# A change to a kernel

A Trainium2 kernel in raw Bass. Each change is traced through the code before it is run; then its result is given, and at the end why.

## The inputs

From the reference program:

~~~python
D_MODEL = 1024
BATCH = 1
SEQ = 256
DEPTH = 2
N_A_LAYERS = DEPTH // 2
N_B_LAYERS = DEPTH - N_A_LAYERS
PLE_DIM = 256
D_FF = 2816
EPS = 1e-6
N_SUBNORMS = 8
MLSTM_HEADS = 4
MLSTM_DV = D_MODEL // MLSTM_HEADS
MLSTM_DK = MLSTM_DV // 2
MLSTM_CHUNK = 128
MLSTM_QK_W = MLSTM_HEADS * MLSTM_DK
MLSTM_IN = 2 * MLSTM_QK_W + 2 * D_MODEL + 2 * MLSTM_HEADS
DIFF_HEAD_DIM = 64
DIFF_HEADS = D_MODEL // (2 * DIFF_HEAD_DIM)
Q_BLOCK = 128
DEPTH_2 = 1
N_HEADS = 16
HEAD_DIM = 64
ATTN_WIDTH = N_HEADS * HEAD_DIM
MOBA_BLOCK = 256
MOBA_TOPK = 3
MOBA_QBLOCK = 32
SSD_EXPAND = 2
SSD_INNER = SSD_EXPAND * D_MODEL
SSD_HEAD_DIM = 64
SSD_HEADS = SSD_INNER // SSD_HEAD_DIM
SSD_GROUPS = 8
SSD_STATE = 128
SSD_CONV = 4
SSD_CHUNK = 256
SSD_GN = SSD_GROUPS * SSD_STATE
SSD_CONV_CH = SSD_INNER + 2 * SSD_GN
PEER_HEADS = 8
PEER_NKEYS = 128
PEER_EXPERTS = PEER_NKEYS * PEER_NKEYS
PEER_QDIM = 256
PEER_TOPK = 16
PEER_TBLOCK = 128
N_BRANCH = 2
DEPTH_3 = 1
CHUNK = 64
D_RNN = 1280
def setup_inputs(seed=0):
    out = dict(first_inputs(seed))
    for name, value in second_inputs(seed + 1).items():
        if name != "x":
            out[name + "_2"] = value
    for name, value in third_inputs(seed + 2).items():
        if name != "x":
            out[name + "_3"] = value
    return out
def setup_inputs(seed=0):
    import zlib
    import numpy as np
    out = dict(_drawn_inputs(seed))
    spreads = {}
    factors = {'norm1_g_2': 6.719,
     'q_norm_g_2': 8.0,
     'k_norm_g_2': 8.0,
     'conv_b_2': 7.612,
     'd_skip_2': 28.792,
     'ssd_norm_g_2': 8.0,
     'norm2_g_2': 8.0,
     'w_peer_q_2': 3.027,
     'peer_keys1_2': 3.084,
     'peer_keys2_2': 3.102,
     'peer_u_2': 3.336,
     'peer_v_2': 3.048,
     'mix_norm_post_3': 16.594,
     'conv_a_b_3': 4.171,
     'b_rg_a_3': 64.0,
     'b_rg_x_3': 64.0,
     'b_merge_3': 64.0,
     'ffn_norm_post_3': 17.246,
     'conv_f_b_3': 26.649,
     'mix_norm_pre_3': 3.971,
     'ffn_norm_pre_3': 3.968}
    for name, (base, spread) in spreads.items():
        noise = np.random.default_rng([zlib.crc32(name.encode()), seed]).standard_normal(out[name].shape)
        drawn = base * np.exp(spread * noise) if base else spread * noise
        out[name] = jnp.asarray(drawn.astype(out[name].dtype))
    for name, factor in factors.items():
        out[name] = (out[name] * factor).astype(out[name].dtype)
    return out
~~~

## The kernel

This version passes the check below. Parts that the changes do not touch are left out, as marked.

~~~python
import math
from contextlib import ExitStack
import numpy as np
import concourse.bass as bass
from concourse import mybir
F32 = mybir.dt.float32
F32R = mybir.dt.float32r
BF16 = mybir.dt.bfloat16
U32 = mybir.dt.uint32
ALU = mybir.AluOpType
ACT = mybir.ActivationFunctionType
AX = mybir.AxisListType
# ... lines 13 to 17 left out
SELECTED = 72
# ... lines 19 to 38 left out
    def __init__(self, sem, at, known, step=1):
        self.sem, self.at, self.known, self.step, self.n, self.fresh = sem, at, known, step, 0, set()
    def mark(self, name=None):
        self.n += self.step
        if name is not None:
            if name in self.fresh:
                raise ValueError(f"{self.sem.name}: {name} twice")
            self.fresh.add(name)
            self.at[name] = self.n
        return self.sem, self.step
    def need(self, name):
        return self.sem, self.at[name] if self.known else self.at.get(name, 0)
    def last(self):
        return self.sem, self.n
class Banks:
    def __init__(self, ids, emptied):
        self.ids, self.emptied, self.n, self.turn, self.where = ids, emptied, 0, {}, {}
# ... lines 56 to 61 left out
        self.turn[b] = self.turn.get(b, 0) + 1
        self.where[name] = b, self.turn[b]
        return b
    def of(self, name):
        return self.where[name][0]
    def done(self, name):
        return self.emptied[self.where[name][0]], 1
    def gone(self, name):
        b, turn = self.where[name]
        return self.emptied[b], turn
# ... lines 72 to 74 left out
    def wait_ge(self, sem, value):
        if value > self.seen.get(sem.name, 0):
            self.h.wait_ge(sem, value)
            self.seen[sem.name] = value
# ... lines 79 to 81 left out
        for _ in range(self.steps):
# ... lines 83 to 85 left out
        for _ in range(n):
# ... lines 87 to 100 left out
    for _ in range(wait):
# ... lines 102 to 109 left out
    for _ in range(n):
# ... lines 111 to 114 left out
def bc(ap, shape):
    return ap.broadcast_to(shape)
def weight_chunks(d):
# ... lines 118 to 142 left out
    def gated(w, nf, width):
# ... lines 144 to 215 left out
def groups_of(n):
    def until(m):
        return min(max(m - FIRST_HOT, 0) * 64 // (LAST_HOT - FIRST_HOT), 64)
    return range(until(n), until(n + 1))
def hot_at(n):
# ... lines 221 to 226 stand in the diff
    "vec", "var", "row_sum", "xn_part", "x_sum", "x_var", "xn_low", "x_turned", "hid", "ffn_lo", "out_lo",
    "prob", "part", "chan",
    "act", "square", "x_square", "xn_high", "turn_hi", "hid_hi", "out_hi", "expd", "gated", "beside",
    "pow", "pool",
# ... lines 231 to 234 left out
class Program:
    def __init__(self, nc, d, out, mem, ctx, marks, known):
# ... lines 237 to 242 left out
        self.dma = {n: Signal(sem("dma_" + n), marks.setdefault(n, {}), known, 16) for n in DMAS}
# ... lines 244 to 248 left out
        self.aux = Banks([4, 5, 6, 7], emptied)
        self.left, self.right = Banks([1, 2], emptied), Banks([3, 0], emptied)
        self.late = Banks([3, 0, 1, 2], emptied)
        self.left.turn = self.right.turn = self.late.turn = self.main.turn
        self.full, self.row_read = {}, {}
        self.chunks, self.chunk_at = weight_chunks(d)
        self.pieces = [(c, i) for c, (_, _, ps) in enumerate(self.chunks) for i in range(len(ps))]
        self.last_piece = np.cumsum([len(ps) for _, _, ps in self.chunks]).tolist()
# ... lines 257 to 288 left out
        done = made = -1
        for n in range(len(self.pieces)):
# ... lines 291 to 294 left out
                done += 1
            made = min(done, n + AHEAD if made < 0 else made + (2 if n in down_of or made < n + AHEAD else 1))
# ... lines 297 to 304 stand in the diff
        for c in range(len(self.chunks)):
            free = [r for r in range(NRAW) if r < 2 or not u + SELECTED // 2 <= c < u + 66]
# ... lines 307 to 317 left out
    def ar(self, off, *shape):
        n = int(np.prod(shape))
        v = self.AR[:, off:off + n]
        if len(shape) == 2:
            v = v.rearrange("p (a b) -> p a b", b=shape[1])
        if len(shape) == 3:
            v = v.rearrange("p (a b c) -> p a b c", b=shape[1], c=shape[2])
        return v
# ... lines 326 to 329 left out
        o, _, p = COL[name]
# ... lines 331 to 343 left out
    def next_four(self, key):
        return self.first_after[key] + (9 if key in ("f01", "f11") else 3)
# ... lines 346 to 372 left out
    def decays(self, g):
        return self.ar(8192 + g % 4 * 1536, 4, 384)
    def gb(self, slot):
        return self.AR[:, 28672 + slot * 1024:28672 + (slot + 1) * 1024]
ROW_LOADS = ["f00", "ml", "f01", "p0", "f10", "df", "f11", "p1", "misc", "m3", "f3"]
# ... lines 378 to 391 left out
def tensor_engine(k):
    nc, ps, X, d = k.nc, k.ps, k.X, k.d
    mm, transpose = nc.tensor.matmul, nc.tensor.transpose
    pe, main, aux, s = On(nc.tensor), k.main, k.aux, k.s
    ident, identb, wide_banks = k.ident, k.identb, k.wide_banks
    mkq, mqk = (bc(k.mask[:, o:o + 128].unsqueeze(1), [128, 2, 128]) for o in (0, 128))
    def weights():
        n = pe.cur
        pe.cur += 1
        pe.go_on()
        pe.wait_ge(k.hi_made, n + 1)
        _, hi, lo = k.piece(n)
        return n, hi, lo
# ... lines 405 to 407 left out
        k.full[name] = s["mm"].last()
    def turn_half(key, prev, j, banks=aux, per=4):
# ... lines 410 to 422 left out
    def turned_x(key, banks=(aux, aux), per=4):
        def of(c, j=None, high=False):
            c0 = c - c % per
            if high:
                return [s["turn_hi"].need((key, j, c))]
            return [banks[i].gone((key, i, c0)) if c % per == per - 1 else s["x_turned"].need((key, i, c))
                    for i in ((0, 1) if j is None else (j,))]
        return of
    def turn(key, src, each, n=8, banks=main):
        for c0 in range(0, n, 8):
            cs = range(c0, c0 + 8, 2)
            banks = aux if c0 else banks
            for c in cs:
                b = banks.take(pe, (key, c))
                for j in range(2):
                    pe.wait_ge(*each(c, j))
                    for cc in range(2):
                        ins = transpose(ps[:, b, cc * 256 + j * 128:cc * 256 + j * 128 + 128],
                                        src[:, j, (c + cc) * 128:(c + cc + 1) * 128], ident[:])
                filled((key, c), ins)
    def turned(key, banks=main):
        def of(c):
            if c % 2 == 0:
                return [s["x_turned"].need((key, c))]
            return [(banks if c < 8 else aux).gone((key, c - c % 2))]
# ... lines 448 to 483 left out
    def turn_back(key, n, names, banks=main):
# ... lines 485 to 582 left out
    def small(key, n, M, ready):
        m, hi, lo = weights()
        b = main.take(pe, (key, "small"))
        for g in range(n):
            gs = slice(g * M, g * M + M)
# ... lines 588 to 603 left out
        k.full[key] = k.piece_read, n + 1
# ... lines 605 to 625 left out
    def gated(key, nf, ready, second=None, third=nothing):
# ... lines 627 to 653 left out
        for _ in range(n):
# ... lines 655 to 675 left out
    def mlstm(prev):
# ... lines 677 to 682 left out
        def decays():
            for _ in range(6):
                yield
            b = aux.take(pe, ("ml", "cols"))
            pe.wait_ge(*s["vec"].need("ml.rows"))
            for i, r in enumerate((a_, m_)):
                for j in range(2):
                    ins = transpose(ps[:, b, i * 256 + j * 128:i * 256 + j * 128 + 128],
                                    r[:, j * 128:(j + 1) * 128], ident[:])
            filled(("ml", "cols"), ins)
            yield
            for h in range(5):
                if h < 4:
                    b = aux.take(pe, ("ml", "w", h))
                    sel = bc(ident[:, h:h + 1], [128, 128])
                    mm(ps[:, b, 0:256], sel, nA, start=True, stop=False)
                    mm(ps[:, b, 256:384], sel, nA[:, 128:256], start=False, stop=False)
                    ins = mm(k.diagonal(b), identb[:], mkq, start=False, stop=True)
                    filled(("ml", "w", h), ins)
                    yield
                if h:
                    n = h - 1
                    b = aux.take(pe, ("ml", "p", n))
                    pe.wait_ge(*main.gone(("ml.k", 2)))
                    mm(ps[:, b, 0:256], kT[:, n, 0:128], qT[:, n, :], start=True, stop=True)
                    ins = mm(ps[:, b, 256:384], kT[:, n, 128:256], qT[:, n, 128:256],
                             start=True, stop=True)
                    filled(("ml", "p", n), ins)
                    yield
# ... lines 712 to 779 left out
    def turn_prob(name, D, need, banks=aux):
# ... lines 781 to 876 left out
    def mix2(prev):
# ... lines 878 to 884 left out
        def turn_qk():
            for _ in range(6):
                yield
            for i, z in enumerate((qt, kt)):
                for c in range(0, 8, 2):
                    b = aux.take(pe, ("m2.qk", i, c))
                    pe.wait_ge(*s["part"].need(("m2.qk", i)))
# ... lines 892 to 898 left out
        def score(h):
            q = k.half_q("m2", 6144, h // 2, h % 2)
            b = aux.take(pe, ("m2", "s", h))
            for i, c in ((0, 6), (1, 2), (1, 6)):
                pe.wait_ge(*aux.gone(("m2.qk", i, c)))
            mm(ps[:, b, 0:128], q[:, 0:128], kT[:, h // 2, 0:128], start=True, stop=True)
            ins = mm(ps[:, b, 128:384], q[:, 128:256], kT[:, h // 2, :], start=True, stop=True)
            filled(("m2", "s", h), ins)
        def attention():
            yield from turn_qk()
            yield from attend("m2", score, vv, qt, E_, dT, main.gone(("m2.v", 512, 1)),
# ... lines 910 to 912 left out
        tokens("m2.ga", 1024, X, rx)
        pe.finish()
# ... lines 915 to 932 stand in the diff
            b = aux.take(pe, ("m2.xs", f))
            pe.wait_ge(*s["act"].need(("m2.conv", f)))
            for q in range(2):
                for j in range(2):
                    ins = transpose(ps[:, b, j * 256 + q * 128:j * 256 + q * 128 + 128],
                                    m[:, q, j * 128:(j + 1) * 128], ident[:])
            filled(("m2.xs", f), ins)
# ... lines 940 to 947 left out
            if 4 <= f < 20:
                turn_x(f - 4)
# ... lines 950 to 971 stand in the diff
                    group(n)
                if n >= 2:
                    sums(n - 2)
            done = until
            if k0 == 0:
                bs = [k.left.take(pe, ("m2.gb", s0, j)) for j in range(2)]
            n, hi, lo = weights()
            rows_mm(bs, n, hi, lo, X, k0, 2, 512, k0 == 0, k0 == 6, rx).then_inc(k.piece_read, 1)
# ... lines 980 to 986 stand in the diff
                b = k.late.take(pe, ("m2.o", c))
                for j in range(2):
                    pe.wait_ge(*s["part"].need(("m2.o", s0, j)))
                    for cc in range(2):
                        ins = transpose(ps[:, b, cc * 256 + j * 128:cc * 256 + j * 128 + 128],
                                        mix[:, j, (c + cc) * 128:(c + cc + 1) * 128], ident[:])
# ... lines 993 to 1005 left out
    def peer(prev):
# ... lines 1007 to 1029 left out
        def selected():
            b0, b1 = aux.take(pe, ("pr", "sel", 0)), aux.take(pe, ("pr", "sel", 1))
            pe.wait_ge(*s["vec"].need("pr.sel"))
# ... lines 1033 to 1037 left out
        def weigh(g):
            b = aux.take(pe, ("pr.w", g))
            pe.wait_ge(*s["prob"].need(("pr.hot", g)))
# ... lines 1041 to 1060 left out
    def mix3(prev):
# ... lines 1062 to 1085 left out
        def score(h):
            q = k.half_q("m3", 17536, h // 2, h % 2)
            b = aux.take(pe, ("m3", "s", h))
            sel, less = k.sel[0:96, h:h + 1], k.sel[0:96, 32 + h:33 + h]
            pe.wait_ge(*main.gone(("m3.k", 6)))
            pe.wait_ge(*s["vec"].need("m3.cx"))
            mm(ps[:, b, 0:384], bc(less, [96, 128]), cx, start=True, stop=False)
            for o, n, q0 in ((0, 128, 0), (128, 256, 128)):
                mm(ps[:, b, o:o + n], cx[:, 128 + q0:256 + q0], bc(sel, [96, n]), start=False, stop=False)
                mm(ps[:, b, o:o + n], q[:, q0:q0 + 128], kT[:, h // 2, 0:n], start=False, stop=False)
            ins = mm(k.diagonal(b), identb[:], mqk, start=False, stop=True)
            filled(("m3", "s", h), ins)
# ... lines 1098 to 1143 left out
def sync_engine(k):
    nc, d, dma, s = k.nc, k.d, k.dma, k.s
    sp = On(nc.sync)
    load = nc.sync.dma_start
# ... lines 1148 to 1151 left out
    rows = {k.chunk_at["misc" if key == "misc" else "down " + key]: key for key in ROW_LOADS}
    for c, (shape, src, _) in enumerate(k.chunks):
# ... lines 1154 to 1179 left out
def gpsimd_engine(k):
    nc, d, dma, s = k.nc, k.d, k.dma, k.s
    gp = On(nc.gpsimd)
    load = nc.gpsimd.dma_start
    st, half = k.st, k.half
    def inverse_root(dst, src, need, name):
        gp.wait_ge(*need)
        nc.gpsimd.tensor_tensor(dst, src, half[:, 0:src.shape[1]], ALU.pow).then_inc(*s["pow"].mark(name))
    def lower(n):
        src, hi, lo = k.piece(n)
        gp.wait_ge(k.hi_made, n + 1)
        nc.gpsimd.tensor_tensor(lo, src, hi.bitcast(F32), ALU.subtract).then_inc(k.lo_pool, 1)
# ... lines 1192 to 1204 left out
    def normed(prev):
        for j in range(2):
            gp.wait_ge(*s["xn_low"].need((prev, j)))
            gp.wait_ge(*s["xn_high"].need((prev, j)))
# ... lines 1209 to 1212 left out
    cc = k.ar(18432, 64)
# ... lines 1214 to 1218 left out
    load(k.ar(13312, 2, 256), d["pT"][0]).then_inc(*dma["pin"].mark(0))
# ... lines 1220 to 1231 left out
    load(k.ar(13312, 2, 256), d["pT"][1]).then_inc(*dma["pin"].mark(1))
# ... lines 1233 to 1235 left out
    load(k.ar(10240, 384), d["kpack"][:, 512:896]).then_inc(*dma["dist_in"].mark("dist"))
    sm = k.ar(10624, 128)
    for i in range(2):
# ... lines 1239 to 1286 stand in the diff
    B0 = 88 * 256
    for j in range(2):
        load(k.ar(B0 - 2048 + 1024 * j, 8, 128), d["keys"][j]).then_inc(*dma["keys_in"].mark(j + 1))
    for n in range(1, SELECTED, 2):
        lower(k.u_first + n)
    OA, OB = k.hot()
    ih1, ih2, gw = k.xsel[:, 0:256], k.xsel[:, 256:512], k.xsel[:, 512:768]
    gp.wait_ge(*k.aux.gone(("pr", "sel", 1)))
    for need in k.chunk_halved(k.hot_after):
        gp.wait_ge(*need)
    for g in range(64):
        if g >= 2:
            gp.wait_ge(*k.full["pr.w", g - 2])
# ... lines 1300 to 1304 left out
    gp.wait_ge(*k.full["pr", "k", 111])
    gp.wait_ge(*dma["spilled"].need("x"))
    load(k.x, k.spill).then_inc(*dma["refilled"].mark("x"))
    residual("pr", False, True)
    normed("pr")
    for i in range(2):
        load(k.ar((17536, 20864)[i], 26, 128), d["rg"][i]).then_inc(*dma["rg_in"].mark(i))
    gp.wait_ge(*k.full["m3.ga", 2])
# ... lines 1313 to 1317 left out
def vector_engine(k):
    nc, ps, X, st, x, XN, d = k.nc, k.ps, k.X, k.st, k.x, k.XN, k.d
    v, main, aux, s, full = On(nc.vector), k.main, k.aux, k.s, k.full
    te = nc.vector
    step = s["vec"]
    v.made = 0
    col, half = k.col, k.half
    def low_to(m):
        while v.made <= min(m, len(k.pieces) - 1):
            if v.made not in k.on_pool:
                src, hi, lo = k.piece(v.made)
                v.wait_ge(k.hi_made, v.made + 1)
                te.tensor_tensor(lo, src, hi.bitcast(F32), ALU.subtract).then_inc(k.lo_made, 1)
            v.made += 1
    def weights():
        low_to(k.upto[v.cur] - 1)
        v.cur += 1
        v.go_on()
    def chained(ins, name=None):
        sem, by = step.mark(name)
        ins.then_inc(sem, by)
        v.wait_ge(*step.last())
# ... lines 1340 to 1351 left out
    def turned_x(key, dst, g, banks=(aux, aux), per=4):
        hi, lo = dst
        def of(j, tiles=range(8)):
            ts = slice(j * 128, (j + 1) * 128)
            for c in tiles:
                c0 = c - c % per
                b = banks[j].of((key, j, c0))
                v.wait_ge(*s["turn_hi"].need((key, j, c0 + per - 1)))
                te.scalar_tensor_tensor(lo[:, c, ts], ps[:, b, (c - c0) * 128:(c - c0) * 128 + 128], g(c),
                                        hi[:, c, ts].bitcast(F32), ALU.mult, ALU.subtract) \
                    .then_inc(*(banks[j].done((key, j, c0)) if c == c0 + per - 1 else s["x_turned"].mark((key, j, c))))
        return of
    def residual(key, src, banks, row, factor, more, arrive, pre=nothing):
# ... lines 1365 to 1599 left out
    def mlstm(prev):
        vx = k.ar(4096, 2, 4, 257)
        row = [k.AR[0:4, 6400 + 256 * i:6656 + 256 * i] for i in range(9)]
        li, lf, e, r0, r1, ones, F_, a_, A_ = row
        m_, nA = e, r0
        ym, wT, Pt = k.ar(9216, 2, 1024), k.ar(11264, 4, 384), k.ar(12800, 4, 384)
        cc = k.ar(18432, 64)
# ... lines 1607 to 1619 left out
        def decays():
            yield from gates()
            for _ in range(4):
                yield
            b = aux.of(("ml", "cols"))
            v.wait_ge(*full["ml", "cols"])
            te.tensor_copy(cc[:, 0:16].rearrange("p (r h) -> p r h", h=4),
                           ps[:, b, :].rearrange("p (r c) -> p r c", c=128)[:, :, 0:4]) \
                .then_inc(*aux.done(("ml", "cols")))
            yield
            for h in range(5):
                if h < 4:
                    yield
                if h:
                    n = h - 1
                    v.wait_ge(*full["ml", "p", n])
                    v.wait_ge(*aux.gone(("ml", "w", n)))
                    te.tensor_tensor(Pt[:, n, :], ps[:, aux.of(("ml", "p", n)), 0:384], wT[:, n, :], ALU.mult) \
                        .then_inc(*aux.done(("ml", "p", n)))
                    yield
# ... lines 1640 to 1664 left out
        for _ in range(4):
# ... lines 1666 to 1734 left out
    def prob_low(key, dT, banks=aux):
# ... lines 1736 to 1869 left out
    def mix2(prev):
# ... lines 1871 to 1886 left out
        def qk_norm():
# ... lines 1888 to 1901 left out
            for i, z in enumerate((qt, kt)):
# ... lines 1903 to 1905 left out
                for j in range(2):
# ... lines 1907 to 1911 left out
                    if j:
                        ins.then_inc(*s["part"].mark(("m2.qk", i)))
# ... lines 1914 to 1920 left out
                te.tensor_scalar(k.odd_heads("m2", c), two(b), col("qn", 1), None, ALU.mult)
# ... lines 1922 to 1936 left out
        def score(h):
            b = aux.of(("m2", "s", h))
            sl = Sb[:, h % 2, :]
            v.wait_ge(*full["m2", "s", h])
            v.wait_ge(*k.dma["dist_in"].need("dist"))
            if h >= 2:
                v.wait_ge(*s["expd"].need(("m2", h - 2)))
            te.scalar_tensor_tensor(sl, dist, -2.0 ** (-8.0 * (h + 1) / 16), ps[:, b, 0:384], ALU.mult, ALU.add) \
                .then_inc(*aux.done(("m2", "s", h)))
            negative_max(32 + 12 * (h % 3), lambda j: sl[:, 0:128] if j == 0 else sl[:, 128:384],
                         aux.gone(("m2", "s", h))).then_inc(*s["row_sum"].mark(("m2", h)))
# ... lines 1948 to 1955 left out
        gA, mix, zz = k.ar(23552, 2, 1024), k.ar(17408, 2, 1024), k.ar(19456, 2, 2048)
        def attn_out(c, j):
            v.wait_ge(*full["m2.ya", c, j])
            v.wait_ge(*s["gated"].need("m2.ga"))
# ... lines 1960 to 1962 left out
        xs, tmpc = k.ar(4096, 2, 2048), k.ar(15360, 6, 256)
        rw = [k.AR[0:96, 23552 + 256 * i:23808 + 256 * i] for i in range(6)]
        dt, e_, r0, r1, ones, ac = rw
        cc, cbs = k.ar(25088, 256), k.ar(25344, 2, 384)
# ... lines 1967 to 1969 left out
        te.tensor_scalar(dt, ps[0:96, main.of(("m2", "small")), 0:256], col("dtb"), None, ALU.add) \
            .then_inc(*main.done(("m2", "small")))
        def dt_rows():
            v.wait_ge(*s["act"].need("m2.e"))
            yield
# ... lines 1975 to 1980 stand in the diff
            chained(te.tensor_scalar(e_, dt, cc[0:96, 255:256], None, ALU.mult))
            yield
# ... lines 1983 to 1993 stand in the diff
            weights()
            m = tmpc[:, f // 2 % 3 * 2:f // 2 % 3 * 2 + 2, :]
            b = main.of(("m2.c", f))
            v.wait_ge(*s["turn_hi"].need(("m2.c", f)))
            for tap in (1, 2, 3):
                for q in range(2):
                    if tap > 1:
                        v.wait_ge(*step.need(("m2.c", f, tap - 1, q)))
# ... lines 2002 to 2004 left out
                    if tap < 3:
                        ins.then_inc(*step.mark(("m2.c", f, tap, q)))
            ins.then_inc(*main.done(("m2.c", f)))
# ... lines 2008 to 2025 stand in the diff
            for q in range(4):
                h = 4 * g + q
                hs = slice(h * 64, h * 64 + 64)
                ins = te.scalar_tensor_tensor(xs[:, :, hs], xs[:, :, hs], gv[:, 256 + h:257 + h],
                                              y[:, :, q * 64:q * 64 + 64], ALU.mult, ALU.add)
# ... lines 2031 to 2036 stand in the diff
            for j in range(2):
                n = 144 + 2 * g + j
                te.tensor_scalar(xs[:, j, gs], xs[:, j, gs], cc[:, n:n + 1], None, ALU.mult) \
                    .then_inc(*s["chan"].mark(("m2", g, j)))
        def moment(g):
            n = 2 * g
            v.wait_ge(*s["square"].need(("m2.y", g)))
# ... lines 2044 to 2065 stand in the diff
        gB, tt, mx = k.ar(15360, 2, 1024), k.ar(2048, 2, 512), k.pair(4096, 8)
        def ssd_out(c):
            for j in range(2):
                v.wait_ge(*full["m2.ys", c, j])
                v.wait_ge(*s["gated"].need("m2.gb"))
                te.tensor_tensor(tt[:, j, :], ps[:, k.late.of(("m2.ys", c, j)), :], gB[:, j, c:c + 512], ALU.mult) \
                    .then_inc(*k.late.done(("m2.ys", c, j)))
            for j in range(2):
                v.wait_ge(*k.late.gone(("m2.ys", c, j)))
                te.tensor_tensor(mix[:, j, c:c + 512], mix[:, j, c:c + 512], tt[:, j, :], ALU.add) \
                    .then_inc(*s["part"].mark(("m2.o", c, j)))
        def mixed(c):
            for f in (c // 128, c // 128 + 2):
                v.wait_ge(*s["out_hi"].need(("m2.o", f)))
                te.tensor_tensor(mx[1][:, f:f + 2, :], two(k.late.of(("m2.o", f))), mx[0][:, f:f + 2, :].bitcast(F32),
                                 ALU.subtract).then_inc(*k.late.done(("m2.o", f)))
# ... lines 2082 to 2089 left out
    def peer(prev):
# ... lines 2091 to 2094 left out
        for _ in range(4):
# ... lines 2096 to 2185 left out
        OA, _ = k.hot()
# ... lines 2187 to 2231 left out
        def part(t):
# ... lines 2233 to 2239 left out
    def mix3(prev):
# ... lines 2241 to 2244 left out
        for i, _ in enumerate(log1p(lm[0], lm[1], lm[2])):
# ... lines 2246 to 2250 left out
        def conv(f0):
# ... lines 2252 to 2262 left out
        for _ in range(4):
# ... lines 2264 to 2267 left out
        rw = [k.AR[0:96, 25216 + 256 * i:25472 + 256 * i] for i in range(4)]
        cum, e_, cumr, ones = rw
# ... lines 2270 to 2272 left out
        te.tensor_scalar(cum, ps[0:96, main.of(("m3", "small")), 0:256], col("fo"), None, ALU.add) \
# ... lines 2274 to 2331 left out
        for _ in cum_rows():
# ... lines 2333 to 2341 left out
        def score(h):
            b = aux.of(("m3", "s", h))
            negative_max(32 + 12 * (h % 3), lambda j: ps[:, b, 0:128] if j == 0 else ps[:, b, 128:384],
                         full["m3", "s", h]).then_inc(*s["row_sum"].mark(("m3", h)))
# ... lines 2346 to 2443 left out
    def scaled(j, h):
        hs = slice(h * 512, (h + 1) * 512)
        te.tensor_scalar(XN[:, j, hs], x[:, j, hs], st[:, 28 + j:29 + j], None, ALU.mult) \
            .then_inc(*s["xn_part"].mark(("in", j, h)))
# ... lines 2448 to 2499 left out
def scalar_engine(k):
    nc, ps, X, st, x, XN, d = k.nc, k.ps, k.X, k.st, k.x, k.XN, k.d
    a, main, aux, s, full = On(nc.scalar), k.main, k.aux, k.s, k.full
# ... lines 2503 to 2515 left out
    def weights():
        high_to(k.upto[a.cur])
        a.cur += 1
        a.go_on()
# ... lines 2520 to 2527 left out
    def turned_x(key, dst, g, banks=(aux, aux), per=4):
        def of(j, parts=range(0, 8, per)):
            ts = slice(j * 128, (j + 1) * 128)
            for c0 in parts:
                b = banks[j].of((key, j, c0))
                a.wait_ge(*full[key, j, c0])
                for c in range(c0, c0 + per):
                    act(dst[0][:, c, ts], ps[:, b, (c - c0) * 128:(c - c0) * 128 + 128], ACT.Copy, scale=g(c)) \
                        .then_inc(*s["turn_hi"].mark((key, j, c)))
        return of
    def residual(key, src, banks, row, factor, more, arrive, pre=nothing, mid=nothing):
# ... lines 2539 to 2719 left out
        act(dst, dst, ACT.Exp, scale=-1.0).then_inc(*s["act"].mark(name))
    def mlstm(prev):
# ... lines 2722 to 2725 left out
        cc = k.ar(18432, 64)
# ... lines 2727 to 2730 left out
        def decays():
            for _ in range(6):
                yield
            a.wait_ge(*aux.gone(("ml", "cols")))
            act(cc[:, 16:24], cc[:, 8:16], ACT.Exp, scale=-1.0).then_inc(*s["act"].mark("ml.em"))
            yield
            for h in range(5):
                if h < 4:
                    b = aux.of(("ml", "w", h))
                    a.wait_ge(*full["ml", "w", h])
                    act(wT[:, h, 0:256], ps[:, b, 0:256], ACT.Exp, bias=cc[:, h:h + 1])
                    act(wT[:, h, 256:384], ps[:, b, 256:384], ACT.Exp, bias=cc[:, 4 + h:5 + h]) \
                        .then_inc(*aux.done(("ml", "w", h)))
                    yield
                if h:
                    yield
# ... lines 2747 to 2756 left out
        for _ in range(4):
# ... lines 2758 to 2885 left out
    def attend(key, src, E_, yT, release):
# ... lines 2887 to 2894 left out
        def out_tiles(c):
            a.wait_ge(*full[key, "y", c])
            act(yT[0][:, c:c + 2, :], two(aux.of((key, "y", c))), ACT.Copy).then_inc(*s["out_hi"].mark((key, c)))
# ... lines 2898 to 2901 left out
    def mix2(prev):
        qt, kt, vv = k.ar(0, 2, 1024), k.ar(2048, 2, 1024), k.ar(4096, 2, 1024)
        Sb, E_, kT = k.ar(10752, 2, 384), k.ar(11520, 2, 384), k.ar(8192, 8, 256)
        zz, gA = k.ar(19456, 2, 2048), k.ar(23552, 2, 1024)
        tokens(lambda c, j: None, 1024)
        def qk_norm():
            for i, z in enumerate((qt, kt)):
                for j in range(2):
                    a.wait_ge(*main.gone(("m2." + "qk"[i], 512, j)))
                    a.wait_ge(*main.gone(("m2." + "qk"[i], 0, j)))
                    if i:
                        a.wait_ge(*s["vec"].need(("m2.red", 0, j)))
# ... lines 2914 to 2938 left out
        act(k.ar(23552, 2048), k.ar(23552, 2048), ACT.Sigmoid).then_inc(*s["gated"].mark("m2.ga"))
        a.wait_ge(*main.gone(("m2.z", 1536, 1)))
        for j in range(2):
            features(nothing, "m2.ya", 2)
            ins = act(zz[:, j, :], zz[:, j, :], ACT.Silu)
        ins.then_inc(*s["gated"].mark("m2.z"))
# ... lines 2945 to 2952 stand in the diff
            exp_neg_abs(e_, dt, "m2.e")
# ... lines 2954 to 2959 stand in the diff
            dst = m if f < 16 else (BT if f < 24 else CT)[:, f % 8:f % 8 + 2, :]
            a.wait_ge(*main.gone(("m2.c", f)))
            act(dst, m, ACT.Silu).then_inc(*s["act"].mark(("m2.conv", f)))
        def rows_x(f):
            a.wait_ge(*full["m2.xs", f])
            act(xs[:, :, f * 128:(f + 2) * 128], ps[:, aux.of(("m2.xs", f)), :].rearrange("p (j c) -> p j c", c=256),
                ACT.Copy).then_inc(*aux.done(("m2.xs", f)))
        a.begin(dt_rows(), 1)
        for f in range(0, 32, 2):
# ... lines 2969 to 2972 left out
            if f >= 6:
                a.wait_ge(*(full["m2.xs", f - 6] if f < 22 else s["act"].need(("m2.conv", f - 6))))
# ... lines 2975 to 2982 left out
        a.finish()
        silu(30)
# ... lines 2985 to 3015 stand in the diff
                    a.wait_ge(*full["m2.gb", c, j])
                    act(gB[:, j, c:c + 512], ps[:, k.left.of(("m2.gb", c, j)), :], ACT.Copy) \
                        .then_inc(*k.left.done(("m2.gb", c, j)))
        ssm(10)
        turned("m2.n", k.pair(8192, 16, lo=19456), lambda c: col("sn", c), n=16, banks=k.late)
        a.wait_ge(*k.left.gone(("m2.gb", 512, 1)))
        act(k.ar(15360, 2048), k.ar(15360, 2048), ACT.Sigmoid).then_inc(*s["gated"].mark("m2.gb"))
        def mixed(c):
            for f in (c // 128, c // 128 + 2):
                a.wait_ge(*full["m2.o", f])
                act(mx[0][:, f:f + 2, :], two(k.late.of(("m2.o", f))), ACT.Copy).then_inc(*s["out_hi"].mark(("m2.o", f)))
# ... lines 3027 to 3031 left out
    def peer(prev):
# ... lines 3033 to 3035 left out
        for _ in range(4):
            weights()
        split("pr.q")
        for f in range(4, 16):
# ... lines 3040 to 3044 left out
            act(qT[:, f, :], ps[:, main.of(("pr.q", f)), 256:512], ACT.Copy).then_inc(*s["beside"].mark(("pr.q", f)))
# ... lines 3046 to 3052 left out
        _, OB = k.hot()
# ... lines 3054 to 3092 left out
        def part(t):
# ... lines 3094 to 3105 left out
    def mix3(prev):
# ... lines 3107 to 3110 left out
        def conv(f0):
# ... lines 3112 to 3117 left out
        for _ in range(4):
# ... lines 3119 to 3128 left out
        rw = [k.AR[0:96, 25216 + 256 * i:25472 + 256 * i] for i in range(2)]
        cum, e_ = rw
# ... lines 3131 to 3133 left out
        for f in range(0, 10, 2):
            for i in range(2):
                b = main.of(("m3.rg", f, i))
                a.wait_ge(*full["m3.rg", f, i])
                for g in range(2):
                    ins = act((rr, ii)[i][:, f + g, :], ps[:, b, g * 256:g * 256 + 256], ACT.Sigmoid,
                              bias=col(("ra", "rx")[i], f + g))
# ... lines 3141 to 3313 left out
def memory(nc, ctx):
# ... lines 3315 to 3319 left out
    AR = sb("AR", [128, 32768])
# ... lines 3321 to 3333 left out
    return (raw, halves, AR, part_at, XX[:], XF, sb("cols", [128, NCOL]),
            sb("ident", [128, 128]), sb("identb", [128, 128], BF16), sb("sel", [128, 48], F32R), sb("iota", [128, 128]),
# ... lines 3336 to 3342 stand in the diff
def in_half(a):
    z = np.zeros_like(a)
    return np.concatenate([np.concatenate([a, z]), np.concatenate([z, a])], 1)
def constants():
    i = np.arange(128)
    ident = np.eye(128, dtype=np.float32)
# ... lines 3349 to 3371 left out
        "cb": tiles(z["conv_b_2"]), "mp": tiles(z["mix_norm_pre_3"]), "fp": tiles(z["ffn_norm_pre_3"]),
# ... lines 3373 to 3399 left out
    full = np.zeros((2, 1280, 1280), np.float32)
# ... lines 3401 to 3415 left out
~~~

## The check

Each version is built for the chip and then run in the instruction-level simulator with its race detector on. The run must end, and the outputs must be finite and agree with the reference within bounds. A version can fail by a data race, a semaphore race, a deadlock, NaN or inf, wrong values, a read of memory that it has not written, or a refusal by the build. The simulator fills memory that was never written with NaN and refuses most reads of bytes that still belong to an earlier tile. The race detector takes semaphore waits and drains, with what follows from them, as order. Queue order serves between TensorE's matmuls and transposes, except in the row-tile case below; on another engine it does not order a compute instruction's write after an earlier compute instruction's read, whatever the distance. It also counts as data races, when nothing orders them, two engines on one PSUM bank and 32-partition quadrant, reads included; two matmuls from different row tiles of one tiling mode into one bank and quadrant; and two Pool instructions in which different Q7 cores both read or both write the same 16 partitions, the cores being counted from each operand's start partition. A wait on an engine's compute instruction covers its earlier compute instructions. Most reads of SBUF or PSUM bytes last written under another tensor's name are refused, padding included.

## Change 1, to the kernel above

~~~diff
--- before.py
+++ after.py
@@ -221,6 +221,8 @@
     return (0,) if n == FIRST_HOT - 1 else [g for g in groups_of(n) if g]
 def weighed_before(f):
     return groups_of(f).stop
+SSM_STEPS = (0, 1, 2, 4, 5, 7, 8, 10)
+POOL_SCALED = 6
 BAND = [(o, i) for o in range(10) for i in range(10)
         if 128 * i < 80 * ((128 * o + 127) // 80 + 1) and 128 * i + 128 > 80 * (128 * o // 80)]
 SIGNALS = [
@@ -297,8 +299,7 @@
             self.upto.append(made)
         u = self.chunk_at["pr.u"]
         self.u_first = self.last_piece[u - 1]
-        self.misc_first = self.last_piece[self.chunk_at["misc"] - 1]
-        self.on_pool = [0] + [self.misc_first + n for n in range(1, 8, 2)] + [self.u_first + n for n in range(1, SELECTED, 2)] + [self.next_four("m3") - 1]
+        self.on_pool = [0] + [self.u_first + n for n in range(1, SELECTED, 2)] + [self.next_four("m3") - 1]
         self.slot, self.loads, self.before = [], [], []
         used = {r: None for r in range(NRAW)}
         count = {r: 0 for r in range(NRAW)}
@@ -915,18 +916,15 @@
         tokens("m2.ya", 1024, k.pair(13312, 8), lambda c: [aux.gone(("m2", "y", c - c % 2))])
         BT, CT = k.ar(0, 8, 256), k.ar(2048, 8, 256)
         xs, tmpc = k.ar(4096, 2, 2048), k.ar(15360, 6, 256)
-        rw = [k.AR[0:32, 23552 + 256 * i:23808 + 256 * i] for i in range(6)]
-        dt, ac = rw[0], rw[5]
+        shift = k.AR[0:32, 24320:24576]
         small("m2", 1, 96, rx)
         def dt_cols():
-            for _ in range(13):
+            for _ in range(16):
                 yield
             b = aux.take(pe, ("m2", "cols"))
-            pe.wait_ge(*s["vec"].need("m2.rows"))
-            for i, r in enumerate((dt, ac)):
-                for j in range(2):
-                    ins = transpose(ps[:, b, i * 64 + j * 32:i * 64 + j * 32 + 32],
-                                    r[:, j * 128:(j + 1) * 128], ident[0:32, 0:32])
+            pe.wait_ge(*s["vec"].need("m2.shift"))
+            for j in range(2):
+                ins = transpose(ps[:, b, j * 32:j * 32 + 32], shift[:, j * 128:(j + 1) * 128], ident[0:32, 0:32])
             filled(("m2", "cols"), ins)
         def turn_x(f):
             m = tmpc[:, f // 2 % 3 * 2:f // 2 % 3 * 2 + 2, :]
@@ -950,22 +948,22 @@
         pe.finish()
         def group(g):
             b = k.right.take(pe, ("m2", "cb", g))
-            pe.wait_ge(*s["act"].need(("m2.conv", 30)))
+            pe.wait_ge(*s["act"].need(("m2.conv", 24 + g - g % 2)))
             mm(ps[:, b, 0:256], BT[:, g, 0:128], CT[:, g, :], start=True, stop=True)
             ins = mm(ps[:, b, 256:384], BT[:, g, 128:256], CT[:, g, 128:256], start=True, stop=True)
             filled(("m2", "cb", g), ins)
         def sums(g):
             b = aux.take(pe, ("m2", "ssm", g))
+            pe.wait_ge(*s["prob"].need(("m2.L", g)))
             for h in range(4 * g, 4 * g + 4):
                 o, L = h % 4 * 64, k.decays(g)[:, h % 4, :]
                 hs = slice(h * 64, h * 64 + 64)
-                pe.wait_ge(*s["prob"].need(("m2.L", h)))
                 mm(ps[:, b, o:o + 64], L[:, 0:128], xs[:, 0, hs], start=True, stop=True)
                 mm(ps[:, b, 256 + o:320 + o], L[:, 128:256], xs[:, 0, hs], start=True, stop=False)
                 ins = mm(ps[:, b, 256 + o:320 + o], L[:, 256:384], xs[:, 1, hs], start=False, stop=True)
             filled(("m2", "ssm", g), ins)
         done = 0
-        for i, until in enumerate((2, 2, 3, 4, 6, 8, 10, 10)):
+        for i, until in enumerate(SSM_STEPS):
             s0, k0 = i // 4 * 512, i % 4 * 2
             for n in range(done, until):
                 if n < 8:
@@ -980,7 +978,8 @@
             if k0 == 6:
                 for j in range(2):
                     k.full["m2.gb", s0, j] = k.piece_read, n + 1
-        turn("m2.n", xs, lambda c, j: s["chan"].need(("m2", c // 2, j)), n=16, banks=k.late)
+        turn("m2.n", xs, lambda c, j: (s["pool"] if c // 2 < POOL_SCALED else s["chan"]).need(("m2", c // 2, j)),
+             n=16, banks=k.late)
         mix = k.ar(17408, 2, 1024)
         def turn_mix(s0):
             for c in (s0 // 128, s0 // 128 + 2):
@@ -1239,48 +1238,42 @@
         for j in range(2):
             o = 32 * i + 16 * j
             inverse_root(sm[:, 64 + o:80 + o], sm[:, o:o + 16], s["var"].need(("m2.qk", i)), ("m2.qk", i, j))
-    cc, xs, zz = k.ar(25088, 256), k.ar(4096, 2, 2048), k.ar(19456, 2, 2048)
+    cc, xs, ac = k.ar(25088, 256), k.ar(4096, 2, 2048), k.AR[0:32, 24832:25088]
     gp.wait_ge(*s["vec"].need("m2.rows"))
-    load(k.rows, k.AR[0:32, 24832:25088]).then_inc(*dma["rows_out"].mark("m2"))
+    load(k.rows[:, 0:256], ac).then_inc(*dma["rows_out"].mark())
+    load(k.rows[:, 256:384], ac[:, 128:256]).then_inc(*dma["rows_out"].mark("m2"))
     def spread(g):
-        rows, L = k.rows[4 * g:4 * g + 4, :], k.decays(g)
         if g == 0:
             gp.wait_ge(*dma["rows_out"].need("m2"))
         if g >= 4:
             gp.wait_ge(*k.full["m2", "ssm", g - 4])
-        load(L[:, :, 0:256], rows.partition_broadcast(128)).then_inc(*dma[f"decay_in{g % 4}"].mark())
-        load(L[:, :, 256:384], rows[:, 128:256].partition_broadcast(128)).then_inc(*dma[f"decay_in{g % 4}"].mark(g))
+        load(k.decays(g), k.rows[4 * g:4 * g + 4, :].partition_broadcast(128)).then_inc(*dma[f"decay_in{g % 4}"].mark(g))
     def masked(g):
         gp.wait_ge(*dma[f"decay_in{g % 4}"].need(g))
         for o in (0, 256):
             L = k.decays(g)[:, :, o:o + 128]
             ins = nc.gpsimd.affine_select(L, L, [[0, 4], [1, 128]], ALU.is_ge, NEG, base=0, channel_multiplier=-1)
         ins.then_inc(*s["pool"].mark(("m2.L", g)))
-    def scaled_by_z(g):
+    def scaled(g):
         gs = slice(g * 256, g * 256 + 256)
-        gp.wait_ge(*s["gated"].need("m2.z"))
-        gp.wait_ge(*k.aux.gone(("m2", "ssm", g)))
-        nc.gpsimd.tensor_tensor(xs[:, :, gs], xs[:, :, gs], zz[:, :, gs], ALU.mult).then_inc(*s["pool"].mark(("m2.y", g)))
-    def root(g):
-        n = 2 * g
-        inverse_root(cc[:, 144 + n:146 + n], cc[:, 128 + n:130 + n], s["var"].need(("m2.g", g)), ("m2.g", g))
+        gp.wait_ge(*s["pow"].need(("m2.g", g)))
+        for j in range(2):
+            n = 144 + 2 * g + j
+            nc.gpsimd.tensor_scalar(xs[:, j, gs], xs[:, j, gs], cc[:, n:n + 1], None, ALU.mult) \
+                .then_inc(*s["pool"].mark(("m2", g, j)))
     for g in range(4):
         spread(g)
     for g in range(4):
         masked(g)
-    lower(k.misc_first + 1)
-    lower(k.misc_first + 3)
     for g in range(8):
+        n = 2 * g
         if g < 4:
             spread(g + 4)
-        scaled_by_z(g)
-        if g >= 1:
-            root(g - 1)
+        inverse_root(cc[:, 144 + n:146 + n], cc[:, 128 + n:130 + n], s["var"].need(("m2.g", g)), ("m2.g", g))
         if g < 4:
             masked(g + 4)
-        if g in (0, 2):
-            lower(k.misc_first + 5 + g)
-    root(7)
+        if g < POOL_SCALED:
+            scaled(g)
     residual("m2", False, True)
     normed("m2")
     load(k.spill, k.x).then_inc(*dma["spilled"].mark("x"))
@@ -1975,6 +1968,7 @@
             yield from log1p(e_, r0, r1)
             yield
             chained(te.scalar_tensor_tensor(dt, dt, 0.0, e_, ALU.max, ALU.add))
+            te.tensor_scalar(r0, dt, 1e-37, None, ALU.max).then_inc(*step.mark("m2.dt"))
             yield
             v.wait_ge(*s["act"].need("m2.al"))
             chained(te.tensor_scalar(cc[0:96, 255:256], cc[0:96, 255:256], -1.0, None, ALU.mult))
@@ -1983,11 +1977,14 @@
             chained(te.memset(ones, 1.0))
             te.tensor_tensor_scan(ac, ones, e_, 0.0, ALU.mult, ALU.add).then_inc(*step.mark("m2.rows"))
             yield
-            b = aux.of(("m2", "cols"))
+            yield
+            v.wait_ge(*s["act"].need("m2.ln"))
+            v.wait_ge(*step.need("m2.rows"))
+            te.tensor_tensor(r1, r0, ac, ALU.subtract).then_inc(*step.mark("m2.shift"))
+            yield
+            yield
             v.wait_ge(*full["m2", "cols"])
-            te.tensor_copy(cc[:, 0:64], ps[:, b, 0:64])
-            te.tensor_scalar(cc[:, 64:128], ps[:, b, 64:128], -1.0, None, ALU.mult) \
-                .then_inc(*aux.done(("m2", "cols")))
+            te.tensor_copy(cc[:, 64:128], ps[:, aux.of(("m2", "cols")), 0:64]).then_inc(*aux.done(("m2", "cols")))
         v.begin(dt_rows(), 1)
         for f in range(0, 32, 2):
             weights()
@@ -2008,18 +2005,12 @@
         v.finish()
         gv = k.gb(ROW_LOADS.index("misc") % 2)
         def group(g):
-            v.wait_ge(*full["m2", "cb", g])
-            te.tensor_copy(cbs[:, g % 2, :], ps[:, k.right.of(("m2", "cb", g)), 0:384]) \
-                .then_inc(*k.right.done(("m2", "cb", g)))
-        def decay(h):
-            L = k.decays(h // 4)[:, h % 4, :]
-            v.wait_ge(*s["act"].need(("m2.L", h)))
-            v.wait_ge(*k.right.gone(("m2", "cb", h // 4)))
-            for j, o in enumerate((slice(0, 256), slice(256, 384))):
-                ins = te.scalar_tensor_tensor(L[:, o], L[:, o], cc[:, 32 * j + h:32 * j + h + 1],
-                                              cbs[:, h // 4 % 2, o], ALU.mult, ALU.mult)
-            ins.then_inc(*s["prob"].mark(("m2.L", h)))
+            v.wait_ge(*s["act"].need(("m2.L", g)))
+            v.wait_ge(*k.right.gone(("m2", "cb", g)))
+            te.tensor_tensor(k.decays(g), k.decays(g), bc(cbs[:, g % 2, :].unsqueeze(1), [128, 4, 384]), ALU.mult) \
+                .then_inc(*s["prob"].mark(("m2.L", g)))
         def sums(g):
+            gs = slice(g * 256, g * 256 + 256)
             v.wait_ge(*full["m2", "ssm", g])
             v.wait_ge(*k.dma[f"gb{ROW_LOADS.index('misc') % 2}"].need("misc"))
             y = ps[:, aux.of(("m2", "ssm", g)), :].rearrange("p (j c) -> p j c", c=256)
@@ -2031,6 +2022,9 @@
             ins.then_inc(*aux.done(("m2", "ssm", g)))
             if g == 7:
                 k.row_read["misc"] = aux.gone(("m2", "ssm", g))
+            v.wait_ge(*aux.gone(("m2", "ssm", g)))
+            v.wait_ge(*s["gated"].need("m2.z"))
+            te.tensor_tensor(xs[:, :, gs], xs[:, :, gs], zz[:, :, gs], ALU.mult).then_inc(*s["part"].mark(("m2.y", g)))
         def scale(g):
             gs = slice(g * 256, g * 256 + 256)
             v.wait_ge(*s["pow"].need(("m2.g", g)))
@@ -2044,22 +2038,20 @@
             te.tensor_scalar(cc[:, 128 + n:130 + n], cc[:, 128 + n:130 + n], 1.0 / 256, 1e-6,
                              ALU.mult, ALU.add).then_inc(*s["var"].mark(("m2.g", g)))
         def ssm(n):
+            if n < 8:
+                group(n)
             if 2 <= n < 10:
                 sums(n - 2)
-            if n < 8:
-                group(n)
-                for h in range(4 * n, 4 * n + 4):
-                    decay(h)
             if 3 <= n < 11:
                 moment(n - 3)
-            if n >= 4:
+            if n - 4 >= POOL_SCALED:
                 scale(n - 4)
         done = 0
-        for until in (1, 2, 3, 4, 6, 8, 10, 10):
+        for until in SSM_STEPS:
+            weights()
             for n in range(done, until):
                 ssm(n)
             done = until
-            weights()
         ssm(10)
         ssm(11)
         turned("m2.n", k.pair(8192, 16, lo=19456), lambda c: col("sn", c), n=16, banks=k.late)
@@ -2945,8 +2937,8 @@
         features(nothing, "m2.ya", 4)
         BT, CT, xs, tmpc = k.ar(0, 8, 256), k.ar(2048, 8, 256), k.ar(4096, 2, 2048), k.ar(15360, 6, 256)
         rw = [k.AR[0:96, 23552 + 256 * i:23808 + 256 * i] for i in range(6)]
-        dt, e_ = rw[0], rw[1]
-        cc = k.ar(25088, 256)
+        dt, e_, r0 = rw[0:3]
+        cc, cbs = k.ar(25088, 256), k.ar(25344, 2, 384)
         weights()
         def dt_rows():
             a.wait_ge(*main.gone(("m2", "small")))
@@ -2954,6 +2946,10 @@
             for _ in range(8):
                 yield
             act(cc[0:96, 255:256], col("al"), ACT.Exp).then_inc(*s["act"].mark("m2.al"))
+            for _ in range(3):
+                yield
+            a.wait_ge(*s["vec"].need("m2.dt"))
+            act(r0, r0, ACT.Ln).then_inc(*s["act"].mark("m2.ln"))
             yield
         def silu(f):
             m = tmpc[:, f // 2 % 3 * 2:f // 2 % 3 * 2 + 2, :]
@@ -2985,31 +2981,41 @@
         act(st[:, 90:91], col("cb"), ACT.Exp)
         def decay(h):
             L = k.decays(h // 4)[:, h % 4, :]
-            a.wait_ge(*s["pool"].need(("m2.L", h // 4)))
+            act(L[:, 0:256], L[:, 0:256], ACT.Exp, bias=cc[:, 64 + h:65 + h])
+            return act(L[:, 256:384], L[:, 256:384], ACT.Exp, bias=cc[:, 96 + h:97 + h])
+        def group(g):
+            a.wait_ge(*s["pool"].need(("m2.L", g)))
             a.wait_ge(*aux.gone(("m2", "cols")))
-            act(L[:, 0:256], L[:, 0:256], ACT.Exp, bias=cc[:, 64 + h:65 + h])
-            act(L[:, 256:384], L[:, 256:384], ACT.Exp, bias=cc[:, 96 + h:97 + h]) \
-                .then_inc(*s["act"].mark(("m2.L", h)))
+            ins = [decay(h) for h in range(4 * g, 4 * g + 4)][-1]
+            ins.then_inc(*s["act"].mark(("m2.L", g)))
+        def score(g):
+            if g >= 2:
+                a.wait_ge(*s["prob"].need(("m2.L", g - 2)))
+            a.wait_ge(*full["m2", "cb", g])
+            act(cbs[:, g % 2, :], ps[:, k.right.of(("m2", "cb", g)), 0:384], ACT.Copy) \
+                .then_inc(*k.right.done(("m2", "cb", g)))
         def sums(g):
-            a.wait_ge(*s["pool"].need(("m2.y", g)))
+            a.wait_ge(*s["part"].need(("m2.y", g)))
             for j in range(2):
                 ins = act(XN[:, j, g % 4 * 256:g % 4 * 256 + 256], xs[:, j, g * 256:g * 256 + 256], ACT.Square,
                           accum_out=cc[:, 128 + j + 2 * g:129 + j + 2 * g])
             ins.then_inc(*s["square"].mark(("m2.y", g)))
         def ssm(n):
             if n < 8:
-                for h in range(4 * n, 4 * n + 4):
-                    decay(h)
+                score(n)
+            if n < 7:
+                group(n + 1)
             if 3 <= n < 11:
                 sums(n - 3)
         gB, mx = k.ar(15360, 2, 1024), k.pair(4096, 8)
         a.wait_ge(*s["act"].need(("m2.conv", 30)))
+        group(0)
         done = 0
-        for i, until in enumerate((1, 2, 3, 4, 6, 8, 10, 10)):
+        for i, until in enumerate(SSM_STEPS):
+            weights()
             for n in range(done, until):
                 ssm(n)
             done = until
-            weights()
             if i % 4 == 3:
                 c = i // 4 * 512
                 for j in range(2):
@@ -3336,7 +3342,7 @@
             sb("mask", [128, 256], BF16), sb("st", [128, 96]), xsel, first[:],
             ctx.enter_context(nc.psum_tensor("ps", [128, 8, 512], F32)),
             nc.dram_tensor("spill", (128, 2, 1024), F32, kind="Internal").ap(),
-            nc.dram_tensor("rows", (32, 256), F32, kind="Internal").ap())
+            nc.dram_tensor("rows", (32, 384), F32, kind="Internal").ap())
 def tiles(a, p=128):
     a = a.reshape(-1, a.shape[-1] // p, p)
     return a.transpose(2, 0, 1).reshape(p, -1)
~~~

### Trace

1. Hunks in order.
- Constants: `SSM_STEPS = (0, 1, 2, 4, 5, 7, 8, 10)` and `POOL_SCALED = 6`.
- `on_pool` loses the four `misc_first` pieces.
- TensorE `dt_cols`: waits 16 yields and transposes only `shift`, AR[0:32, 24320:24576].
- TensorE `group`, `sums`, the loop and `turn("m2.n")`: narrower waits, one `prob` name per g, `pool` or `chan` by g.
- Pool: `rows` stored in two DMAs, one decay load per g, `scaled` added, `scaled_by_z` and `lower` removed, root moved.
- Vector: `r0`, `r1` for the shift; one broadcast multiply per g; the z product moved here; `ssm` reordered.
- Scalar: `Ln` of `r0`; `cbs` copies moved here; exp grouped, one group ahead.
- Memory: `rows` becomes (32, 384).

2. Row arithmetic. `rw[i]` sits at 23552+256i, so r0 = 24064, r1 = 24320, ac = 24832. TensorE's `shift` is r1 and Pool's `ac` is rw[5]. Old: exp(ac_q − ac_k), times dt_k, times score. New: r1 = ln(max(dt, 1e-37)) − ac, used as the exp bias, giving exp(ac_q − ac_k + ln dt_k). The product is equal, and 1e-37 is a normal fp32. Transposes fill columns 0:32 (j=0) and 32:64 (j=1); the copy puts them in cc[64:128], and the biases read `64 + h` and `96 + h`. The values agree.

3. Are r0 and r1 ordered? `chained` on dt waits for its own completion, which covers the earlier reads of r0, r1 by `log1p`. The r0 write marks "m2.dt"; Scalar waits for it, then marks "m2.ln". Vector waits on "m2.ln" and on "m2.rows" before writing r1; TensorE waits on "m2.shift". Each access has its wait.

4. Does the move to 16 yields block? Thirty-two pieces mean thirty-two `go_on` calls, so the transposes fall at the seventeenth, in the middle of the convolution matmuls. Vector waits on `full["m2", "cols"]` in its own loop or in `v.finish()`. The last convolution matmul, f=30, needs banks released by earlier f, not Vector's f=30. The yields of `log1p` are left out, so exact trips cannot be counted; nothing printed closes a cycle here.

5. `rows`: two stores raise `rows_out` by 16 each, and "m2" is marked at the second. The wait at g=0 is for the full total, so both have landed. The rows hold ac, then ac[128:256], and the [128, 4, 384] broadcast matches the old layout of `k.decays(g)`. The wait per `decay_in` slot comes from the same marks. This holds.

6. `cbs`: Scalar waits `prob` of g−2 before rewriting slot g%2 and `full["m2","cb",g]` before reading PSUM. Vector waits `right.gone`, which Scalar's copy now increments. The multiply has a step-0 middle dimension on an SBUF input and is otherwise element for element; both inputs start at partition 0. TensorE's CT[g] comes from f = 24 + g − g%2, the pair holding tile g. These are sound.

7. z product: Vector waits its own `aux.gone(("m2","ssm",g))` and `gated` "m2.z", then multiplies and marks `part` ("m2.y", g); Scalar's square waits on that. The later overwrite of the zz area by the low halves of "m2.n" follows `moment(7)`, which waits on the squares. It closes.

8. Now the cycle of the SSM loop. Pool first issues `spread` 0..3 and `masked` 0..3. Then trip g=0 runs in this order:
- `spread(g + 4)`: spread(4), waiting on `full["m2","ssm",0]`;
- `inverse_root(..., s["var"].need(("m2.g", g)), ...)`: its first line is `gp.wait_ge(*need)`, so Pool stops until var ("m2.g", 0);
- `masked(g + 4)`: masked(4), which marks pool ("m2.L", 4).
In the old code root(g−1) was guarded by `if g >= 1`, so masked(4) had no root before it.

9. Scalar's order. group(0) is before the loop. With SSM_STEPS: i=0 none; i=1 n=0: score(0), group(1); i=2 n=1: score(1), group(2); i=3 n=2: score(2), group(3), then n=3: score(3), `if n < 7: group(n + 1)` which is group(4), and only then `if 3 <= n < 11: sums(n - 3)`, which is sums(0). Groups 0 to 3 are met by masked 0..3. group(4) begins `a.wait_ge(*s["pool"].need(("m2.L", 4)))`.

10. Can that wait be met before sums(0)? Pool marks L 4 only past the root of g=0. The root needs var ("m2.g", 0), marked by Vector's `moment(0)` at n=3. `moment` waits `s["square"].need(("m2.y", 0))`. That mark is made by Scalar's sums(0), behind group(4) in Scalar's own stream. The cycle: Scalar group(4) → Pool masked(4) → Pool root(0) → Vector moment(0) → Scalar sums(0) → behind Scalar group(4). Could an earlier pool increment satisfy the value? The Pool marks are ordered, and L 4 is the next one after L 3; scaled(0) comes after it. No other increment fills the count.

11. Do the engines get that far? TensorE: i=1 group 0; i=2 group 1; i=3 group(2), sums(0) after prob L 0, group(3), sums(1) after prob L 1. Vector: group 0 at i=1, group 1 at i=2, then at i=3 group(2), sums(0), group(3), sums(1), moment(0). Scalar's score(2) needs prob L 0 and cb 2, score(3) needs prob L 1 and cb 3; all arrive. So Vector parks at moment(0), Pool at root(0), Scalar at group(4). The Trainium skill describes the Scalar queue as strict FIFO, so sums(0) cannot pass the blocked instruction.

12. Remaining places. `scaled` waits on the `pow` mark of its own g and writes xs; `turn` waits pool for c//2 < 6, chan for 6 and 7, matching `if n - 4 >= POOL_SCALED`. Removing the misc `lower` calls matches `on_pool`, and Vector's `low_to` takes those pieces. Whether left-out lines still use `misc_first` is not shown.

13. Weighing: the arithmetic, the DMA counts and the moved accesses hold where printed. The cycle of step 10 does not depend on timing, so it is met on every schedule, at the first use of the second half of the decays. The forecast is that the run stops with Scalar, Pool and Vector waiting on one another, before any output is written.

Verdict before the run: it deadlocks (chance of passing: 3 in 100).

### Result

The version deadlocked.

~~~text
DeadlockException: Deadlock detected!
simulate(): machine quiescent with 20 timeline(s) still parked — deadlock:
  core 0 I-22550: parked on SemWait { wait: SyncWait { sync_type: semaphore, id: 115, ant_name: Some("square"), wait_mode: sem_ge_imm, wait_value: Some(53), wait_reg: None }, receive_overhead_ns: 7 }
  core 0 I-27897: parked on SemWait { wait: SyncWait { sync_type: semaphore, id: 125, ant_name: Some("pool"), wait_mode: sem_ge_imm, wait_value: Some(5), wait_reg: None }, receive_overhead_ns: 8 }
[cut]
~~~

## Trying a fix

Step 10 found it. `square` at 53 fits Vector's `moment(0)`; `pool` at 5 fits Scalar's `group(4)`, the fifth mark if L 0 to L 3 are the first four. `masked(g + 4)` must precede `inverse_root` in Pool's trip; Scalar's order may stay.

~~~diff
--- before.py
+++ after.py
@@ -1270,7 +1270,7 @@
         if g < 4:
             spread(g + 4)
-        inverse_root(cc[:, 144 + n:146 + n], cc[:, 128 + n:130 + n], s["var"].need(("m2.g", g)), ("m2.g", g))
         if g < 4:
             masked(g + 4)
+        inverse_root(cc[:, 144 + n:146 + n], cc[:, 128 + n:130 + n], s["var"].need(("m2.g", g)), ("m2.g", g))
         if g < POOL_SCALED:
             scaled(g)
~~~

`masked(4)` now needs only `spread(4)`, hence `full["m2", "ssm", 0]`. For groups 5 to 7, Pool first finishes the root of g - 5, whose squares Scalar made one step before it asks for the mask. No mark count or memory range changes. What remains is a race or a wrong value in later code that the deadlock kept from running, or a wait in a left-out line. Chance of passing: 86 in 100.

The patched version passed the check.

The pass confirms that the swap removes the deadlock and that no second fault in the change fails this check; the patched version was not run on a chip. It cures the fault and keeps the change. For g below 4, each root now stands behind the wait for the decay load of group g + 4 and behind its masking. "must precede" holds only while ScalarE's order stays: by the code (not run), `sums(n - 3)` before `group(n + 1)` in ScalarE's `ssm` would also break the cycle.

## Why change 1 failed

The deciding rule comes from the code: waits in one engine's stream are met in program order, so a mark cannot be made while an earlier wait in its own stream depends on it. Before the change, `if g >= 1` around `root(g - 1)` kept `masked(4)` free of any root, and ScalarE asked for the mask of group 4 only in `ssm(4)`, after `sums(0)` in `ssm(3)`. The change altered both orders, and the cycle needs both. A chip would hang as well (not run): the Trainium skill's hang guide lists an unsatisfiable set of semaphore waits as a usual cause.

The trace in hindsight. The forecast was right, and by the real cause. Steps 8 to 10 decided it, and they hold. Step 4 rested on the left-out trips of `log1p`, and step 12 left open any unseen use of `misc_first`; the patched version keeps both parts of the change and passes, so neither fails the check. The trace named no second fault, and the run showed none.

To carry over. When a change reorders waits and marks in an engine's stream, for instance by moving a wait earlier or by working a group ahead, write out the streams of every engine in the chain for the first trips affected. Follow each wait to its producer, and on through the waits ahead of that producer, checking whether the chain comes back to the first wait.
